# A change to a kernel

A Trainium2 kernel in raw Bass. Each change is traced through the code before it is run; then its result is given, and at the end why.

## The inputs

From the reference program:

~~~python
D_MODEL = 1024
BATCH = 1
SEQ = 2048
DEPTH = 1
EPS = 1e-6
NEG_INF = -1e30
ATTN_HEADS = 8
ATTN_KV_HEADS = 2
ATTN_HEAD_DIM = 64
ATTN_WIDTH = ATTN_HEADS * ATTN_HEAD_DIM
ATTN_KV_WIDTH = ATTN_KV_HEADS * ATTN_HEAD_DIM
WINDOW = 128
BLOCK = 128
NUM_BUCKETS = 32
MAX_DISTANCE = 128
GLA_HEADS = 4
GLA_KEY_DIM = 64
GLA_VALUE_DIM = 128
GLA_KEY_WIDTH = GLA_HEADS * GLA_KEY_DIM
GLA_WIDTH = GLA_HEADS * GLA_VALUE_DIM
GLA_GATE_RANK = 16
GLA_GATE_NORMALIZER = 16.0
GLA_CHUNK = 64
MIX_WIDTH = ATTN_WIDTH + GLA_WIDTH
SPLIT_SIZES = (ATTN_WIDTH, ATTN_KV_WIDTH, ATTN_KV_WIDTH, ATTN_WIDTH,
               GLA_KEY_WIDTH, GLA_KEY_WIDTH, GLA_WIDTH, GLA_WIDTH, GLA_GATE_RANK)
N_IN = sum(SPLIT_SIZES)
kernel_name = "hybrid_swa_sink_gla_parallel_heads"
_drawn_inputs = setup_inputs
def setup_inputs(seed: int = 0) -> dict:
    key = jax.random.key(seed)
    ks = jax.random.split(key, 11)
    nrm = jax.random.normal
    return {
        "x": nrm(ks[0], (BATCH, SEQ, D_MODEL), jnp.float32),
        "norm_gain": 1.0 + 0.01 * nrm(ks[1], (DEPTH, D_MODEL), jnp.float32),
        "w_in": nrm(ks[2], (DEPTH, D_MODEL, N_IN), jnp.float32) * D_MODEL ** -0.5,
        "w_gate_up": nrm(ks[3], (DEPTH, GLA_GATE_RANK, GLA_KEY_WIDTH), jnp.float32) * GLA_GATE_RANK ** -0.5,
        "b_gate": 0.1 * nrm(ks[4], (DEPTH, GLA_KEY_WIDTH), jnp.float32),
        "rel_bias": 0.1 * nrm(ks[5], (NUM_BUCKETS, ATTN_HEADS), jnp.float32),
        "sinks": 0.5 * nrm(ks[6], (DEPTH, ATTN_HEADS), jnp.float32),
        "gla_norm_gain": 1.0 + 0.01 * nrm(ks[7], (DEPTH, GLA_VALUE_DIM), jnp.float32),
        "w_out": nrm(ks[8], (DEPTH, MIX_WIDTH, D_MODEL), jnp.float32) * MIX_WIDTH ** -0.5,
        "final_norm_gain": 1.0 + 0.01 * nrm(ks[9], (D_MODEL,), jnp.float32),
    }
def setup_inputs(seed=0):
    import zlib
    import numpy as np
    out = dict(_drawn_inputs(seed))
    spreads = {}
    factors = {'norm_gain': 6.528,
     'b_gate': 3.321,
     'rel_bias': 8.0,
     'sinks': 8.0,
     'gla_norm_gain': 8.0,
     'final_norm_gain': 5.703}
    for name, (base, spread) in spreads.items():
        noise = np.random.default_rng([zlib.crc32(name.encode()), seed]).standard_normal(out[name].shape)
        drawn = base * np.exp(spread * noise) if base else spread * noise
        out[name] = __import__('jax').numpy.asarray(drawn.astype(out[name].dtype))
    for name, factor in factors.items():
        out[name] = (out[name] * factor).astype(out[name].dtype)
    return out
~~~

## The kernel

This version passes the check below. Parts that the changes do not touch are left out, as marked.

~~~python
from contextlib import ExitStack
import numpy as np
import concourse.bass as bass
from concourse import mybir
F32 = mybir.dt.float32
F32R = mybir.dt.float32r
BF16 = mybir.dt.bfloat16
ALU = mybir.AluOpType
ACT = mybir.ActivationFunctionType
P = 128
D = 1024
S = 2048
T = S // P
KT = D // P
EPS = 1e-6
NEG = -1e30
AH, AKV, AD = 8, 2, 64
AG = AH // AKV
AW, AKW = AH * AD, AKV * AD
NUM_BUCKETS, MAX_DISTANCE, WINDOW = 32, 128, 128
GH, GK, GV, GR, GC = 4, 64, 128, 16, 64
GKW, GW = GH * GK, GH * GV
GATE_NORM = 16.0
C_Q, C_KV = 0, AW
C_ZA = C_KV + 2 * AKW
C_QK = C_ZA + AW
C_V = C_QK + 2 * GKW
C_ZG = C_V + GW
C_R = C_ZG + GW
N_IN = C_R + GR
HALF = KT // 2
NW = 512
G_ZA, G_ZG, G_KV, G_Q, G_QK, G_V, G_OUT0, G_OUT1 = range(8)
G_COLS = ((C_ZA, AW), (C_ZG, GW), (C_KV, 2 * AKW), (C_Q, AW), (C_QK, 2 * GKW), (C_V, GW), (0, NW), (NW, NW))
# ... lines 35 to 73 left out
def is_t(t, n):
    return isinstance(t, int) and t == n
# ... lines 76 to 83 left out
def hybrid_block(nc, x, norm_gain, w_in, w_gate_up, b_gate, rel_bias, sinks, gla_norm_gain, w_out,
# ... lines 85 to 87 left out
    w_in_k = w_in.rearrange("l (k p) n -> (l p) k n", p=P)
    w_out_h = w_out.rearrange("l (h d) n -> (l d) h n", d=AD)
    w_out_k = w_out.rearrange("l (k p) n -> (l p) k n", p=P)
    mix_dram = nc.dram_tensor("mix_scratch", (T, P, D), F32).ap()
    ht_dram = nc.dram_tensor("ht_scratch", (T, P, 2 * KT * P), F32).ap()
    line_dram = nc.dram_tensor("bias_lines", (AH, P, 3 * P), F32)
    with ExitStack() as ctx:
        def sb(name, shape, dt=F32):
            return ctx.enter_context(nc.sbuf_tensor(name, shape, dt))
        def bank(name):
            return ctx.enter_context(nc.psum_tensor(name, [P, 512], F32))
        def sem(name):
            return ctx.enter_context(nc.semaphore(name))
        w_block = [sb(f"w_block{i}", [P, 2, KT, NW], F32R) for i in range(3)]
        xb = sb("xb", [P, 2, D])
        ht = sb("ht", [P, 2, 2, KT, P], F32R)
# ... lines 104 to 110 stand in the diff
        half = sb("half", [P, AH])
# ... lines 112 to 120 stand in the diff
        sinkd = sb("sinkd", [P, AH])
        esink = sb("esink", [P, AH])
        psum_row = sb("psum_row", [P, AH])
        den = sb("den", [P, AH])
        rden = sb("rden", [P, AH])
        rel_t = sb("rel_t", [AH, NUM_BUCKETS])
        x_loaded = [sem(f"x_loaded{i}") for i in range(2)]
        const_loaded = sem("const_loaded")
# ... lines 129 to 134 left out
        bias_loaded = sem("bias_loaded")
        bias_widened = sem("bias_widened")
# ... lines 137 to 142 stand in the diff
        w_r_lo = sem("w_r_lo")
        ss_ready = sem("ss_ready")
# ... lines 145 to 152 left out
        def hold(eng):
            eng.sem_inc(held, 1)
# ... lines 155 to 158 left out
        def rstd_x(pool, n, slot):
            pool.wait_ge(ss_ready, n + 1)
            hold(pool)
            nc.gpsimd.tensor_scalar(ms[:, slot:slot + 1], ss[:, slot:slot + 1], 1.0 / D, EPS,
                                    ALU.mult, ALU.add).then_inc(ms_ready, 1)
# ... lines 164 to 166 left out
        def scale_x(dve, n, slot):
            dve.wait_ge(rstd_ready, n + 1)
            nc.vector.tensor_scalar(xb[:, slot, :], xb[:, slot, :], rstd[:, slot:slot + 1], None,
                                    ALU.mult).then_inc(h_ready, 1)
# ... lines 171 to 174 left out
        def load_raw(sp, g, i):
            c0, n = G_COLS[g]
# ... lines 177 to 186 left out
            src = w_out_k if g >= G_OUT0 else w_in_k
            pieces = n // (2 * AKW)
            if g >= G_OUT0 and i < 2:
                for r in range(2):
                    for kv in range(AKV):
                        sp.dma_start(raw_pair(g, i)[AD * kv:AD * kv + AD, pieces * r:pieces * r + pieces, :],
                                     w_out_h[:, AG * kv + 2 * i + r, c0:c0 + n]
                                     .rearrange("p (c n) -> p c n", n=2 * AKW)).then_inc(loaded, 16)
                return
            for r in range(2):
                sp.dma_start(raw_pair(g, i)[:, pieces * r:pieces * r + pieces, :],
                             src[:, 2 * i + r, c0:c0 + n].rearrange("p (c n) -> p c n", n=2 * AKW))\
                  .then_inc(loaded, 16)
# ... lines 200 to 206 stand in the diff
                gain = gla_gain_col[:, 0:1] if kt >= HALF else 1.0
            return raw, dst, gain
        def split_hi(act, g, kts):
            for kt in kts:
                raw, dst, gain = split_views(g, kt)
# ... lines 212 to 219 left out
                nc.scalar.activation(dst[:, 0], raw, ACT.Copy, scale=gain).then_inc(w_hi, 1)
        def split_lo(dve, g, kts):
            for kt in kts:
                raw, dst, gain = split_views(g, kt)
# ... lines 224 to 240 stand in the diff
        tp = [bank(f"tp{i}") for i in range(3)]
        sc = [bank(f"sc{i}") for i in range(2)]
        oa = bank("oa")
# ... lines 244 to 250 stand in the diff
            bias = sba("bias", [P, AH, 3 * P])
            q_s = sba("q_s", [P, AW])
            q2t = sba("q2t", [P, AH, P], F32R)
            k_s = sba("k_s", [P, AKV, 2, AD])
            k2t = sba("k2t", [P, 2, 2, AKV, P], F32R)
            va = sba("va", [P, 2, AKV, AD])
            gate_a = sba("gate_a", [P, 2, AW])
            gate_s = sba("gate_s", [P, AG, AKV, AD])
            gate_t = sba("gate_t", [P, AW])
            gate_g = sba("gate_g", [P, 2, GW])
            mixa = sba("mixa", [P, 2, AW])
# ... lines 262 to 269 left out
            oa_filled = sem("oa_filled")
# ... lines 271 to 282 left out
            gate_scaled = sem("gate_scaled")
# ... lines 284 to 291 left out
                eng.wait_ge(tp_drained[a_bank(k)], a_prior(t, k) + 1)
        with ExitStack() as pb:
            def sbb(name, shape, dt=F32):
                return pb.enter_context(nc.sbuf_tensor(name, shape, dt))
            w_out1 = sbb("w_out1", [P, 2, KT, NW], F32R)
            yb = sbb("yb", [P, 2, D])
            mix = sbb("mix", [P, D])
            mix_t = sbb("mix_t", [P, 2, KT, P], F32R)
            gain_row = sbb("gain_row", [P, D])
            scan_mask = sbb("scan_mask", [P, 2 * P])
            qk = sbb("qk", [P, 2 * GKW])
            vb = sbb("vb", [P, GW])
            l_b = sbb("l_b", [P, 2 * P])
            ls_b = sbb("ls_b", [P, 2 * P])
            b_b = sbb("b_b", [P, 2, 2, GC])
            bl = sbb("bl", [P, 2, 2, 2])
            e_up = sbb("e_up", [P, 2, P])
            e_dn = sbb("e_dn", [P, 2, P])
            q_dec = sbb("q_dec", [P, 2, P])
            k_dec = sbb("k_dec", [P, 2, P])
            k_tok = sbb("k_tok", [P, 2, P])
            a_t = sbb("a_t", [P, 2, 2, P])
            state = sbb("state", [P, 2, GV])
            state_x = sbb("state_x", [P, 2, GV])
            junk_y = sbb("junk_y", [P, D], BF16)
            junk_g = sbb("junk_g", [P, GH, GV], BF16)
            fsum = sbb("fsum", [P, 2])
            fexp = sbb("fexp", [P, 2])
            ss4 = sbb("ss4", [P, GH])
            ms4 = sbb("ms4", [P, GH])
            rs4 = sbb("rs4", [P, GH])
            ssy = sbb("ssy", [P, 2])
            msy = sbb("msy", [P, 2])
            rsy = sbb("rsy", [P, 2])
            rb = tp[2]
# ... lines 327 to 330 left out
            mix_g = mix[:, AW:D].rearrange("p (j o v) -> p o j v", o=2, v=GV)
            u_b = at[0][:, 256:512].rearrange("p (j v) -> p j v", v=GV)
            b_acc_filled = sem("b_acc_filled")
            b_acc_drained = [sem(f"b_acc_drained{i}") for i in range(2)]
# ... lines 335 to 340 stand in the diff
            b_scanned = sem("b_scanned")
            bl_ready = sem("bl_ready")
# ... lines 343 to 375 left out
        w_home = (w_block[0], w_block[1], w_kv, w_block[2], w_block[0], w_block[1], w_block[2], w_out1)
        with nc.Block() as block:
            @block.sync
            def _(sp):
                sp.dma_start(xb[:, 0, :], x_t[0]).then_inc(x_loaded[0], 16)
                sp.dma_start(gain_col[:], norm_gain.rearrange("l (k p) -> (l p) k", p=P),
# ... lines 382 to 385 left out
                sp.dma_start(rel_t[:], rel_bias.rearrange("b h -> h b"),
                             allow_slow_non_contiguous=True).then_inc(const_loaded, 16)
                sp.dma_start(sink[:], sinks[0].partition_broadcast(P)).then_inc(const_loaded, 16)
# ... lines 389 to 396 stand in the diff
                sp.wait_ge(tp_filled, 2)
                sp.dma_start(xb[:, 0, :], x_t[2]).then_inc(x_loaded[0], 16)
                sp.wait_ge(line_set, 2 + len(runs))
                sp.dma_start(line_dram.ap(), line.unsqueeze(1).to_broadcast((AH, P, 3 * P))).then_inc(line_stored, 16)
                sp.wait_ge(line_stored, 16)
                for h in range(AH):
# ... lines 403 to 409 stand in the diff
                    if not is_t(t, 0):
                        settle(sp)
# ... lines 412 to 415 left out
                    sp.dma_start(mix_dram[t, :, AW:D], gate_g[:, p, :]).then_inc(gate_stored, 16)
                    if not (isinstance(t, int) and t == 0):
# ... lines 418 to 420 left out
                    if not (isinstance(t, int) and t > T - 3):
# ... lines 422 to 451 left out
                def step(t, p):
# ... lines 453 to 462 left out
                    if not is_t(t, 0):
# ... lines 464 to 466 left out
                        if not is_t(t, 1):
# ... lines 468 to 485 left out
            def _(pool):
                nc.gpsimd.memset(half[:], -0.5).then_inc(const_set, 1)
                nc.gpsimd.memset(ident[:], 0.0).then_inc(ident_set, 1)
                pool.wait_ge(ident_set, 1)
                nc.gpsimd.affine_select(out=ident[:], in_=ident[:], compare_op=ALU.not_equal,
                                        fill=1.0, base=0, pattern=[[-1, P]],
# ... lines 492 to 498 stand in the diff
                                            ALU.add).then_inc(line_set, 1)
                def add_one(t, j):
                    pool.wait_ge(e_ready, 2 * t + (j + 1))
                    hold(pool)
                    nc.gpsimd.tensor_scalar(ez[:, j, :], ez[:, j, :], 1.0, None, ALU.add)\
                        .then_inc(e1_ready, 1)
                def step(t, p):
                    first = isinstance(t, int) and t == 0
                    second = is_t(t, 1)
                    tail = isinstance(t, int) and t == T
                    if not tail:
# ... lines 510 to 515 left out
                        if is_t(t, 1):
# ... lines 517 to 521 left out
                        nc.gpsimd.tensor_tensor(gate_a[:, p, :], ez[:, 2, :], ez[:, 0, :], ALU.mult)\
# ... lines 523 to 525 left out
                    if not first:
# ... lines 527 to 531 left out
                        nc.gpsimd.tensor_tensor(
                            gate_s[:, :, :, :].rearrange("p i g d -> p g i d"),
                            gate_a[:, 1 - p, :].rearrange("p (g i d) -> p g i d", g=AKV, d=AD),
                            rden[:, :].rearrange("p (g i) -> p g i", g=AKV).unsqueeze(3)
                            .to_broadcast((P, AKV, AG, AD)), ALU.mult).then_inc(gate_scaled, 1)
                    if not tail:
                        pool.wait_ge(rec_ready, 4 * t + 4)
                        pool.wait_ge(acc_drained[1], 2 * t + 1)
                        if not (isinstance(t, int) and t < 2):
                            pool.wait_ge(gate_stored, 16 * t - 16)
                        nc.gpsimd.tensor_tensor(gate_g[:, p, :], ez[:, 3, :], ez[:, 1, :], ALU.mult)\
                            .then_inc(gate_ready, 1)
                steps(pool, step)
                pass_a_done(pool)
                nc.gpsimd.memset(state_x[:], 0.0).then_inc(b_set, 1)
                nc.gpsimd.memset(bl[:], 0.0).then_inc(b_set, 1)
                nc.gpsimd.memset(scan_mask[:], 1.0).then_inc(b_set, 1)
                pool.wait_ge(b_set, 3)
# ... lines 550 to 555 stand in the diff
                        nc.gpsimd.affine_select(
                            out=a_t[:], in_=a_t[:], compare_op=ALU.is_ge, fill=0.0, base=0,
                            pattern=[[0, 2], [0, 2], [1, P]], channel_multiplier=-1).then_inc(at_masked, 1)
                    if not (isinstance(t, int) and t < 2):
                        scale_y(t, p)
                    if not is_t(t, 0):
                        pool.wait_ge(ss4_ready, 4 * t)
                        hold(pool)
                        nc.gpsimd.tensor_scalar(ms4[:], ss4[:], 1.0 / GV, EPS, ALU.mult, ALU.add)\
# ... lines 565 to 570 left out
                        g = mix[:, AW:D].rearrange("p (h v) -> p h v", v=GV)
                        nc.gpsimd.tensor_tensor(g, g, rs4[:, :].unsqueeze(2).to_broadcast((P, GH, GV)),
                                                ALU.mult).then_inc(mixg_scaled, 1)
                def scale_y(t, p):
                    pool.wait_ge(ssy_ready, t - 1)
                    hold(pool)
                    nc.gpsimd.tensor_scalar(msy[:, p:p + 1], ssy[:, p:p + 1], 1.0 / D, EPS,
                                            ALU.mult, ALU.add).then_inc(msy_ready, 1)
# ... lines 579 to 584 left out
            def _(act):
# ... lines 586 to 588 left out
                def h_part_hi(t, k, slot):
                    if k == 0 and not (isinstance(t, int) and t < 2):
                        act.wait_ge(ht_stored[slot], 8 * t - (0 if slot else 8))
                    act.wait_ge(tp_filled, a_filled(t, 6 + k))
                    nc.scalar.activation(ht[:, slot, 0, HALF * k:HALF * k + HALF, :],
                                         tp[a_bank(6 + k)][:, :].rearrange("p (k c) -> p k c", c=P),
                                         ACT.Copy).then_inc(h_hi, 1)
                split_hi(act, G_ZA, range(2))
                for j in range(2):
                    act.wait_ge(tp_filled, j + 1)
                    nc.scalar.activation(ht[:, 0, 0, HALF * j:HALF * j + HALF, :],
                                         tp[j][:, :].rearrange("p (k c) -> p k c", c=P),
                                         ACT.Copy).then_inc(h_hi, 1)
                split_hi(act, G_ZA, range(2, KT))
# ... lines 603 to 609 stand in the diff
                    tail = isinstance(t, int) and t == T
                    cols = P if second else 2 * P
                    if not tail:
                        square_x(act, t + 1, 1 - p, 8 * t + (16 if p == 0 else 24))
                    if not first:
                        act.wait_ge(tp_filled, a_filled(t, 0))
                        for odd in range(2):
                            rows, heads, src = q_views(odd)
                            nc.scalar.activation(q2t[rows, heads, :], src, ACT.Copy).then_inc(q_hi, 1)
                    def exp_z(j):
# ... lines 620 to 622 left out
                        nc.scalar.activation(ez[:, j, :], acc[j][:, :], ACT.Exp, scale=-1.0)\
                            .then_inc(e_ready, 1)
                        nc.scalar.activation(ez[:, 2 + j, :], acc[j][:, :], ACT.Copy)\
# ... lines 626 to 632 left out
                    def probs_t_out(j):
                        act.wait_ge(tp_filled, a_filled(t, 1 + j))
                        b = a_bank(1 + j)
                        src = tp[b][:, :].rearrange("p (h s c) -> p h s c", h=2, s=2)
                        nc.scalar.activation(probs_t[:, 2 * j:2 * j + 2, 0:cols // P, :], src[:, :, 0:cols // P, :],
                                             ACT.Copy).then_inc(tp_drained[b], 1)
                    last = isinstance(t, int) and t == T - 1
                    if not tail:
# ... lines 641 to 646 stand in the diff
                        split_hi(act, G_V, range(4, 8))
                    if not first:
# ... lines 649 to 666 left out
                    if not first:
# ... lines 668 to 670 left out
                        nc.scalar.activation(gate_t[:], tp[a_bank(5)][:, :], ACT.Copy)\
                            .then_inc(tp_drained[a_bank(5)], 1)
                    if not tail:
# ... lines 674 to 676 left out
                        nc.scalar.activation(k2t[:, 0, p, :, :], tp[a_bank(8)][:, 0:AKV * P].rearrange(
                            "p (h c) -> p h c", h=AKV), ACT.Copy).then_inc(k_hi, 1)
                        act.wait_ge(acc_filled, 4 * t + 4)
                        if not first:
# ... lines 681 to 688 stand in the diff
                pass_a_done(act)
                def hi_part(t, k, dst, counter):
                    act.wait_ge(b_tp_filled, b_filled(t, k))
                    nc.scalar.activation(dst, tp[k % 2][:, :].rearrange("p (k c) -> p k c", c=P),
                                         ACT.Copy).then_inc(counter, 1)
                def mix_hi_part(t):
                    act.wait_ge(mix_loaded, 16 * t)
                    if not is_t(t, 1):
                        act.wait_ge(b_acc_filled, acc_use(t - 1, 3) + 1)
                    nc.scalar.activation(mix_t[:, 0, 0:HALF, :], mix[:, 0:AW].rearrange(
                        "p (k c) -> p k c", c=P), ACT.Copy).then_inc(mix_hi, 1)
                def square_y(t, p):
                    act.wait_ge(b_acc_drained[1], acc_prior(t - 1, 3) + 1)
                    nc.scalar.activation(junk_y[:], yb[:, p, :], ACT.Square,
                                         accum_out=ssy[:, p:p + 1]).then_inc(ssy_ready, 1)
                def step(t, p):
                    first, tail = is_t(t, 0), is_t(t, T)
                    if not (isinstance(t, int) and (t < 2 or t == T)):
# ... lines 707 to 709 left out
                    if not first:
                        act.wait_ge(at_filled, t)
                        nc.scalar.activation(a_t[:, 0, :, :], at[0][:, 0:2 * P].rearrange(
                            "p (j c) -> p j c", c=P), ACT.Copy)
                        nc.scalar.activation(a_t[:, 1, :, :], at[1][:, 0:2 * P].rearrange(
                            "p (j c) -> p j c", c=P), ACT.Copy).then_inc(at_copied, 1)
# ... lines 716 to 720 left out
                    if not tail:
                        act.wait_ge(b_acc_filled, acc_use(t, 0) + 1)
                        nc.scalar.activation(qk[:, 0:GKW], acc[0][:, 0:GKW], ACT.Copy,
                                             scale=GK ** -0.5)
                        nc.scalar.activation(qk[:, GKW:], acc[0][:, GKW:], ACT.Copy)\
                            .then_inc(b_acc_drained[0], 1)
                        act.wait_ge(r_filled, 2 * t + 2)
# ... lines 728 to 732 left out
                        nc.scalar.activation(l_b[:], l_b[:], ACT.Exp, scale=-1.0).then_inc(l_ready, 1)
# ... lines 734 to 746 left out
                    if not tail:
# ... lines 748 to 755 left out
                        nc.scalar.activation(vb[:], acc[1][:, :], ACT.Copy).then_inc(b_acc_drained[1], 1)
# ... lines 757 to 760 left out
                    if not tail:
                        act.wait_ge(b_tp_filled, b_filled(t, 3))
                        nc.scalar.activation(k_tok[:], tp[1][:, 0:2 * P].rearrange(
                            "p (j c) -> p j c", c=P), ACT.Copy).then_inc(b_tp_drained[1], 1)
# ... lines 765 to 767 left out
            def _(dve):
# ... lines 769 to 772 left out
                for j in range(2):
                    dve.wait_ge(h_hi, j + 1)
                    nc.vector.tensor_tensor(ht[:, 0, 1, HALF * j:HALF * j + HALF, :],
                                            tp[j][:, :].rearrange("p (k c) -> p k c", c=P),
                                            ht[:, 0, 0, HALF * j:HALF * j + HALF, :].bitcast(F32),
                                            ALU.subtract).then_inc(tp_drained[j], 1)
                split_lo(dve, G_ZA, range(2, KT))
                split_lo(dve, G_ZG, range(KT))
                def step(t, p):
# ... lines 782 to 785 left out
                    def bias_max(h0):
                        for h in range(h0, h0 + 4):
                            dve.wait_ge(sc_filled, 4 * t + (h // 2 - 3))
                            hold(dve)
                            b = (h // 2) % 2
                            src = sc[b][:, (h % 2) * 2 * P:(h % 2) * 2 * P + cols]
                            last = nc.vector.tensor_tensor_reduce(
                                probs[:, h, 0:cols], src, bias[:, h, p * P:p * P + cols], 1.0, sink[:, h:h + 1],
# ... lines 794 to 798 left out
                        nc.vector.tensor_scalar(nmx[:, h0:h0 + 4], mx[:, h0:h0 + 4], -1.0, None,
                                                ALU.mult).then_inc(nmx_ready, 1)
# ... lines 801 to 804 left out
                    def probs_t_out(j):
                        dve.wait_ge(tp_filled, a_filled(t, 1 + j))
                        b = a_bank(1 + j)
                        src = tp[b][:, :].rearrange("p (h s c) -> p h s c", h=2, s=2)
                        nc.vector.tensor_copy(probs_t[:, 2 * j:2 * j + 2, 0:cols // P, :],
                                              src[:, :, 0:cols // P, :]).then_inc(tp_drained[b], 1)
                    if not tail:
# ... lines 812 to 818 stand in the diff
                        for odd in range(2):
                            rows, heads, src = q_views(odd)
                            other = slice(AD - AD * odd, 2 * AD - AD * odd)
                            last = nc.vector.tensor_tensor(q2t[other, heads, :], src,
                                                           q2t[rows, heads, :].bitcast(F32), ALU.subtract)
# ... lines 824 to 856 left out
                    if not tail:
# ... lines 858 to 860 left out
                        if not first:
                            dve.wait_ge(tp_filled, a_filled(t, 0))
# ... lines 863 to 868 stand in the diff
                            "p (h d) -> p h d", d=AD)).then_inc(acc_drained[0], 1)
                    if not first:
# ... lines 871 to 874 left out
                        nc.vector.tensor_tensor(mixa[:, 1 - p, :], oa[:, :], gate_t[:],
                                                ALU.mult).then_inc(mixa_ready, 1)
                    if not tail:
                        for k in range(2):
                            dve.wait_ge(h_hi, 2 * t + (3 + k))
                            nc.vector.tensor_tensor(
                                ht[:, 1 - p, 1, HALF * k:HALF * k + HALF, :],
                                tp[a_bank(6 + k)][:, :].rearrange("p (k c) -> p k c", c=P),
                                ht[:, 1 - p, 0, HALF * k:HALF * k + HALF, :].bitcast(F32),
                                ALU.subtract).then_inc(tp_drained[a_bank(6 + k)], 1)
# ... lines 885 to 890 left out
                        nc.vector.tensor_tensor(k2t[:, 1, p, :, :], tp[a_bank(8)][:, 0:AKV * P].rearrange(
                            "p (h c) -> p h c", h=AKV), k2t[:, 0, p, :, :].bitcast(F32), ALU.subtract)\
# ... lines 893 to 900 stand in the diff
                pass_a_done(dve)
                dve.wait_ge(b_set, 4)
                def lo_part(t, k, dst, hi, counter, count):
                    dve.wait_ge(counter, count)
                    nc.vector.tensor_tensor(dst, tp[k % 2][:, :].rearrange("p (k c) -> p k c", c=P),
                                            hi.bitcast(F32), ALU.subtract).then_inc(b_tp_drained[k % 2], 1)
                def mix_lo_part(t):
                    dve.wait_ge(mix_hi, 2 * t - 1)
                    nc.vector.tensor_tensor(mix_t[:, 1, 0:HALF, :], mix[:, 0:AW].rearrange(
                        "p (k c) -> p k c", c=P), mix_t[:, 0, 0:HALF, :].bitcast(F32), ALU.subtract)\
                        .then_inc(mix_lo, 1)
                def finish(t, p):
                    if is_t(t, 2):
                        dve.wait_ge(gain_loaded_b, 16)
                    dve.wait_ge(rsy_ready, t - 1)
                    nc.vector.scalar_tensor_tensor(out=yb[:, p, :], in0=yb[:, p, :], scalar=rsy[:, p:p + 1],
                                                   in1=gain_row[:], op0=ALU.mult, op1=ALU.mult)\
                        .then_inc(y_scaled, 1)
                def step(t, p):
                    first, tail = is_t(t, 0), is_t(t, T)
                    if tail:
                        mix_lo_part(t)
                    if not (isinstance(t, int) and t < 2):
# ... lines 924 to 931 left out
                    if not tail:
# ... lines 933 to 939 left out
                        nc.vector.tensor_tensor_scan(
                            b_b[:].rearrange("p j c i -> p (j c i)"), scan_mask[:], ls_b[:], 0.0,
                            ALU.mult, ALU.add).then_inc(b_scanned, 1)
# ... lines 943 to 947 left out
                        nc.vector.tensor_tensor(b_b[:, :, 0, :], b_b[:, :, 0, :],
                                                bl[:, p, :, 0:1].to_broadcast((P, 2, GC)),
                                                ALU.subtract).then_inc(b_mid, 1)
                    if not first:
                        dve.wait_ge(o_filled, t)
                    if not tail:
# ... lines 954 to 956 left out
                        for j in range(2):
                            nc.vector.tensor_scalar(state[:, j, :], state_x[:, j, :], fexp[:, j:j + 1], None,
                                                    ALU.mult).then_inc(state_ready, 1)
# ... lines 960 to 967 left out
                    if not tail:
# ... lines 969 to 972 left out
                        nc.vector.tensor_tensor(k_dec[:], tp[0][:, 2 * P:4 * P].rearrange(
                            "p (j c) -> p j c", c=P), e_dn[:], ALU.mult).then_inc(b_tp_drained[0], 1)
                    if is_t(t, 1):
                        split_lo(dve, G_OUT1, range(HALF, KT))
                    if not first:
                        for g in range(2):
# ... lines 979 to 982 left out
                            nc.vector.tensor_tensor(half_y, acc[g][:, :], half_y, ALU.add)\
# ... lines 984 to 987 left out
            def _(pe):
                def h_transposes(t, k, slot, xslot):
                    b = a_bank(6 + k)
                    for c in range(4):
                        kt = HALF * k + c
                        last = nc.tensor.transpose(tp[b][:, c * P:(c + 1) * P],
                                                   xb[:, xslot, kt * P:(kt + 1) * P], ident[:])
                    last.then_inc(tp_filled, 1)
                def project_b(b, g, p, kts, unsplit):
                    for kt in kts:
                        if unsplit:
                            pe.wait_ge(w_lo, split_count(g, kt))
                        for i, (a, w) in enumerate(((0, 0), (0, 1), (1, 0))):
                            last = nc.tensor.matmul(acc[b][:, :], ht[:, p, a, kt, :],
                                                    w_home[g][:, w, kt, :],
# ... lines 1003 to 1005 left out
                def gate_product(t):
                    pe.wait_ge(rt_copied, t + 1)
                    for j in range(2):
# ... lines 1009 to 1020 stand in the diff
                    for c in range(4):
                        kt = HALF * j + c
                        last = nc.tensor.transpose(tp[j][:, c * P:(c + 1) * P],
                                                   xb[:, 0, kt * P:(kt + 1) * P], ident[:])
                    last.then_inc(tp_filled, 1)
                def step(t, p):
                    first = isinstance(t, int) and t == 0
# ... lines 1028 to 1040 stand in the diff
                                                            start=(kt == 0 and i == 0),
                                                            stop=(kt == KT - 1 and i == 2))
                        if 1 in halves:
                            last.then_inc(acc_filled, 1)
                    def q_transposes():
# ... lines 1046 to 1048 left out
                        for c in range(4):
                            last = nc.tensor.transpose(tp[b][:, c * P:(c + 1) * P],
                                                       q_s[:, c * P:(c + 1) * P], ident[:])
# ... lines 1052 to 1091 left out
                    def gate_transposes():
                        b = a_bank(5)
                        pe.wait_ge(tp_drained[b], a_prior(t, 5))
                        pe.wait_ge(gate_scaled, t)
                        for i in range(AG):
                            last = nc.tensor.transpose(tp[b][:, i * P:(i + 1) * P],
                                                       gate_s[:, i, :, :].rearrange("p g d -> p (g d)"),
                                                       ident[:])
                        last.then_inc(tp_filled, 1)
                    if tail:
# ... lines 1102 to 1111 left out
                        probs_transposes(1)
                        project_b(1, G_V, 0, range(HALF, KT), True)
# ... lines 1114 to 1121 stand in the diff
                        return
                    if first:
# ... lines 1124 to 1141 left out
                    project(G_KV, (0,))
# ... lines 1143 to 1145 left out
                    project(G_KV, (1,))
# ... lines 1147 to 1163 left out
                def step(t, p):
                    first, second, tail = is_t(t, 0), is_t(t, 1), is_t(t, T)
# ... lines 1166 to 1168 left out
                    def output(g, kts, at=t):
                        if 0 in kts:
                            acc_free(2 + g, at)
                        for kt in kts:
                            if second:
                                pe.wait_ge(w_lo, split_count(G_OUT0 + g, kt))
                            for i, (a, w) in enumerate(((0, 0), (0, 1), (1, 0))):
                                last = nc.tensor.matmul(acc[g][:, :], mix_t[:, a, kt, :],
                                                        w_home[G_OUT0 + g][:, w, kt, :],
# ... lines 1178 to 1186 left out
                    if not tail:
                        if not (first or second):
# ... lines 1189 to 1195 stand in the diff
                            pe.wait_ge(x_state, t - 1)
                            pe.wait_ge(at_copied, t - 1)
# ... lines 1198 to 1223 left out
                    if not first:
# ... lines 1225 to 1228 left out
                        for h in range(GH):
                            rows = slice(GK * (h % 2), GK * (h % 2) + GK)
                            dst = o_b[h % 2][:, h // 2, :]
# ... lines 1232 to 1243 left out
                    if not first:
                        tp_free(1)
                        pe.wait_ge(mix_ready, t)
                        for c in range(HALF):
                            last = nc.tensor.transpose(tp[1][:, c * P:(c + 1) * P],
                                                       mix[:, AW + c * P:AW + (c + 1) * P], ident[:])
                        last.then_inc(b_tp_filled, 1)
                    if not tail:
                        tp_free(2)
                        acc_data(pe, t, 0)
                        for c in range(4):
                            last = nc.tensor.transpose(tp[0][:, c * P:(c + 1) * P],
                                                       qk[:, c * P:(c + 1) * P], ident[:])
# ... lines 1257 to 1263 left out
                    if first:
                        pe.wait_ge(ht_loaded[1], 16)
# ... lines 1266 to 1272 stand in the diff
                        for j in range(2):
                            last = nc.tensor.transpose(tp[1][:, j * P:(j + 1) * P], k_dec[:, j, :], ident[:])
# ... lines 1275 to 1277 left out
                    elif not (first or is_t(t, T - 1)):
                        output(1, range(KT))
                steps(pe, step)
_INS = ["x", "norm_gain", "w_in", "w_gate_up", "b_gate", "rel_bias", "sinks", "gla_norm_gain", "w_out",
        "final_norm_gain"]
def kernel(**inputs):
# ... lines 1284 to 1294 left out
    args.append(nc.dram_tensor("out_0_dram", (1, S, D), F32, kind="ExternalOutput").ap())
# ... lines 1296 to 1298 left out
~~~

## The check

Each version is built for the chip and then run in the instruction-level simulator with its race detector on. The run must end, and the outputs must be finite and agree with the reference within bounds. A version can fail by a data race, a semaphore race, a deadlock, NaN or inf, wrong values, a read of memory that it has not written, or a refusal by the build. The simulator fills memory that was never written with NaN and refuses most reads of bytes that still belong to an earlier tile. The race detector takes semaphore waits and drains, with what follows from them, as order. Queue order serves between TensorE's matmuls and transposes, except in the row-tile case below; on another engine it does not order a compute instruction's write after an earlier compute instruction's read, whatever the distance. It also counts as data races, when nothing orders them, two engines on one PSUM bank and 32-partition quadrant, reads included; two matmuls from different row tiles of one tiling mode into one bank and quadrant; and two Pool instructions in which different Q7 cores both read or both write the same 16 partitions, the cores being counted from each operand's start partition. A wait on an engine's compute instruction covers its earlier compute instructions. Most reads of SBUF or PSUM bytes last written under another tensor's name are refused, padding included.

## Change 1, to the kernel above

~~~diff
--- before.py
+++ after.py
@@ -104,7 +104,6 @@
         junk = sb("junk", [P, D], BF16)
         ez = sb("ez", [P, 4, AW])
         raw_out = ez[:, :, :].rearrange("p (i m) (c n) -> p i (m c) n", i=2, n=2 * AKW)
-        stage_r = sb("stage_r", [P, KT, GR])
         ident = sb("ident", [P, P])
         gain_col = sb("gain_col", [P, KT])
         gla_gain_col = sb("gla_gain_col", [P, 1])
@@ -112,9 +111,11 @@
         ss = sb("ss", [P, 2])
         ms = sb("ms", [P, 2])
         rstd = sb("rstd", [P, 2])
-        w_r = sb("w_r", [P, KT, 2 * GR], F32R)
-        r_t = sb("r_t", [2 * GR + 1, P])
-        w_up = sb("w_up", [2 * GR + 1, GKW])
+        r_all = sb("r_all", [P, T, GR])
+        stage_r = r_all[:, T - KT:T, :]
+        r_in = sb("r_in", [P, 2, GR])
+        r_t = sb("r_t", [GR + 1, P])
+        w_up = sb("w_up", [GR + 1, GKW])
         sink = sb("sink", [P, AH])
         mx = sb("mx", [P, AH])
         nmx = sb("nmx", [P, AH])
@@ -137,6 +138,7 @@
         raw_loaded = [sem(f"raw_loaded{i}") for i in range(HALF)]
         raw_out_loaded = [sem(f"raw_out_loaded{i}") for i in range(2)]
         raw_r_loaded = sem("raw_r_loaded")
+        r_gained = sem("r_gained")
         w_hi = sem("w_hi")
         w_lo = sem("w_lo")
         w_r_hi = sem("w_r_hi")
@@ -200,7 +202,7 @@
         def split_views(g, kt):
             pieces = G_COLS[g][1] // (2 * AKW)
             raw = raw_pair(g, kt // 2)[:, pieces * (kt % 2):pieces * (kt % 2) + pieces, :]
-            dst = w_home[g][:, :, kt, :].rearrange("p s (c n) -> p s c n", n=2 * AKW)
+            dst = w_home[g][:, :, kt, 0:G_COLS[g][1]].rearrange("p s (c n) -> p s c n", n=2 * AKW)
             if g < G_OUT0:
                 gain = gain_col[:, kt:kt + 1]
             else:
@@ -224,17 +226,17 @@
                 dve.wait_ge(w_hi, split_count(g, kt))
                 nc.vector.scalar_tensor_tensor(out=dst[:, 1], in0=raw, scalar=gain, in1=dst[:, 0].bitcast(F32),
                                                op0=ALU.mult, op1=ALU.subtract).then_inc(w_lo, 1)
+        def gain_r():
+            nc.vector.wait_ge(raw_r_loaded, 16)
+            nc.vector.tensor_tensor(stage_r, stage_r, gain_col[:, :].unsqueeze(2).to_broadcast((P, KT, GR)),
+                                    ALU.mult).then_inc(r_gained, 1)
         def split_r_hi():
-            nc.scalar.wait_ge(raw_r_loaded, 16)
-            for kt in range(KT):
-                nc.scalar.activation(w_r[:, kt, 0:GR], stage_r[:, kt, :], ACT.Copy,
-                                     scale=gain_col[:, kt:kt + 1]).then_inc(w_r_hi, 1)
+            nc.scalar.wait_ge(r_gained, 1)
+            nc.scalar.activation(w_kv[:, 0, :, 2 * AKW:], stage_r, ACT.Copy).then_inc(w_r_hi, 1)
         def split_r_lo():
-            for kt in range(KT):
-                nc.vector.wait_ge(w_r_hi, kt + 1)
-                nc.vector.scalar_tensor_tensor(
-                    out=w_r[:, kt, GR:], in0=stage_r[:, kt, :], scalar=gain_col[:, kt:kt + 1],
-                    in1=w_r[:, kt, 0:GR].bitcast(F32), op0=ALU.mult, op1=ALU.subtract).then_inc(w_r_lo, 1)
+            nc.vector.wait_ge(w_r_hi, 1)
+            nc.vector.tensor_tensor(w_kv[:, 1, :, 2 * AKW:], stage_r, w_kv[:, 0, :, 2 * AKW:].bitcast(F32),
+                                    ALU.subtract).then_inc(w_r_lo, 1)
         def ht_bytes(slot):
             return ht[:, slot].rearrange("p s k c -> p (s k c)").bitcast(F32)
         acc = [bank(f"acc{i}") for i in range(2)]
@@ -244,7 +246,7 @@
         with ExitStack() as pa:
             def sba(name, shape, dt=F32):
                 return pa.enter_context(nc.sbuf_tensor(name, shape, dt))
-            w_kv = sba("w_kv", [P, 2, KT, 2 * AKW], F32R)
+            w_kv = sba("w_kv", [P, 2, KT, 2 * AKW + GR], F32R)
             raw_w = sba("raw_w", [P, HALF, 4, 2 * AKW])
             probs = sba("probs", [P, AH, 2 * P])
             probs_t = sba("probs_t", [P, AH, 2, P])
@@ -335,6 +337,7 @@
             b_tp_filled = sem("b_tp_filled")
             b_tp_drained = [sem(f"b_tp_drained{i}") for i in range(2)]
             r_filled = sem("r_filled")
+            r_moved = sem("r_moved")
             rt_copied = sem("rt_copied")
             l_ready = sem("l_ready")
             ls_ready = sem("ls_ready")
@@ -389,8 +392,8 @@
                 sp.dma_start(gla_gain_col[:], gla_norm_gain.rearrange("l v -> v l"),
                              allow_slow_non_contiguous=True).then_inc(const_loaded, 16)
                 sp.dma_start(w_up[0:GR, :], w_gate_up[0]).then_inc(const_loaded, 16)
-                sp.dma_start(w_up[GR:2 * GR, :], w_gate_up[0]).then_inc(const_loaded, 16)
-                sp.dma_start(w_up[2 * GR:, :], b_gate).then_inc(const_loaded, 16)
+                sp.dma_start(w_up[GR:, :], b_gate).then_inc(const_loaded, 16)
+                sp.dma_start(stage_r, w_in_k[:, :, C_R:N_IN]).then_inc(raw_r_loaded, 16)
                 for g in (G_ZG, G_KV, G_Q):
                     for i in range(HALF):
                         load_raw(sp, g, i)
@@ -403,7 +406,6 @@
                     sp.dma_start(bias[:, h, 0:2 * P],
                                  bass.AP(line_dram, h * P * 3 * P + P - 1, [[3 * P - 1, P], [1, 2 * P]]))\
                       .then_inc(bias_loaded, 16)
-                sp.dma_start(stage_r[:], w_in_k[:, :, C_R:N_IN]).then_inc(raw_r_loaded, 16)
                 for i in range(HALF):
                     load_raw(sp, G_QK, i)
                 def step(t, p, index):
@@ -492,7 +494,7 @@
                                         channel_multiplier=1).then_inc(ident_set, 1)
                 nc.gpsimd.memset(r_t[:], 1.0).then_inc(const_set, 1)
                 rstd_x(pool, 0, 0)
-                pool.wait_ge(const_loaded, 96)
+                pool.wait_ge(const_loaded, 80)
                 pool.wait_ge(line_set, 2)
                 for a, b, k in runs:
                     nc.gpsimd.tensor_scalar(line[:, a:b], zline[:, 0:b - a], rel_t[:, k:k + 1], None,
@@ -550,6 +552,10 @@
                 nc.gpsimd.memset(scan_mask[:].rearrange("p (c j) -> p c j", j=GC)[:, :, 0:1], 0.0)\
                     .then_inc(b_set, 1)
                 def step(t, p):
+                    if not (isinstance(t, int) and t in (0, T - 1, T)):
+                        pool.wait_ge(rt_copied, t)
+                        hold(pool)
+                        nc.gpsimd.tensor_copy(r_in[:, 1 - p, :], r_all[:, t + 1, :]).then_inc(r_moved, 1)
                     if not is_t(t, 0):
                         pool.wait_ge(at_copied, t)
                         hold(pool)
@@ -603,7 +609,7 @@
                 split_hi(act, G_ZG, range(KT))
                 def r_out(t):
                     act.wait_ge(r_filled, 2 * t + 1)
-                    nc.scalar.activation(r_t[0:2 * GR, :], rb[0:2 * GR, 0:P], ACT.Copy).then_inc(rt_copied, 1)
+                    nc.scalar.activation(r_t[0:GR, :], rb[0:GR, 0:P], ACT.Copy).then_inc(rt_copied, 1)
                 def step(t, p):
                     first = isinstance(t, int) and t == 0
                     second = isinstance(t, int) and t == 1
@@ -641,6 +647,7 @@
                         exp_z(0)
                     if first:
                         split_hi(act, G_KV, range(KT))
+                        split_r_hi()
                     if last:
                         split_hi(act, G_QK, range(2))
                     if tail:
@@ -681,8 +688,6 @@
                             act.wait_ge(tp_filled, a_filled(t, 0))
                         nc.scalar.activation(q_s[:], acc[1][:, :], ACT.Copy, scale=AD ** -0.5)\
                             .then_inc(acc_drained[1], 1)
-                    if is_t(t, T - 2):
-                        split_r_hi()
                     if last:
                         split_hi(act, G_V, range(4))
                 steps(act, step)
@@ -812,7 +817,9 @@
                         scale_x(dve, t + 1, 1 - p)
                     last_tile = isinstance(t, int) and t == T - 1
                     if first:
+                        gain_r()
                         split_lo(dve, G_KV, range(KT))
+                        split_r_lo()
                         split_lo(dve, G_Q, range(KT))
                     if not first:
                         dve.wait_ge(q_hi, 2 * t)
@@ -863,6 +870,7 @@
                         for c in range(2):
                             nc.vector.tensor_copy(k_s[:, :, c, :], acc[0][:, 0:AKW].rearrange(
                                 "p (h d) -> p h d", d=AD))
+                        nc.vector.tensor_copy(r_all[:, t, :], acc[0][:, 2 * AKW:2 * AKW + GR])
                         if not first:
                             dve.wait_ge(oa_filled, t)
                         nc.vector.tensor_copy(va[:, p, :, :], acc[0][:, AKW:2 * AKW].rearrange(
@@ -893,8 +901,6 @@
                             .then_inc(tp_drained[a_bank(8)], 1)
                     if second:
                         dve.wait_ge(bias_widened, 1)
-                    if is_t(t, T - 2):
-                        split_r_lo()
                     if last_tile:
                         split_lo(dve, G_V, range(4))
                 steps(dve, step)
@@ -1009,12 +1015,9 @@
                         last = nc.tensor.matmul(rb[:, 256 + j * P:256 + (j + 1) * P],
                                                 w_up[:, j * P:(j + 1) * P], r_t[:], start=True, stop=True)
                     last.then_inc(r_filled, 1)
-                def project_r(p):
-                    for kt in range(KT):
-                        for s in range(2):
-                            last = nc.tensor.matmul(rb[0:2 * GR, 0:P], w_r[:, kt, :], ht[:, p, s, kt, :],
-                                                    start=(kt == 0 and s == 0), stop=(kt == KT - 1 and s == 1))
-                    last.then_inc(r_filled, 1)
+                def transpose_r(t, p):
+                    src = r_all[:, t, :] if is_t(t, 0) or is_t(t, 1) else r_in[:, p, :]
+                    nc.tensor.transpose(rb[0:GR, 0:P], src, ident[:]).then_inc(r_filled, 1)
                 pe.wait_ge(ident_set, 2)
                 pe.wait_ge(h_ready, 1)
                 for j in range(2):
@@ -1028,13 +1031,15 @@
                     second = isinstance(t, int) and t == 1
                     tail = isinstance(t, int) and t == T
                     def project(g, halves):
-                        b, n = g % 2, G_COLS[g][1]
+                        b, n = g % 2, G_COLS[g][1] + (GR if g == G_KV else 0)
                         if 0 in halves and not (first and g < 2):
                             pe.wait_ge(acc_drained[b], 2 * t + g // 2)
                         for half_ in halves:
                             for kt in range(HALF * half_, HALF * half_ + HALF):
                                 if first:
                                     pe.wait_ge(w_lo, split_count(g, kt))
+                                if first and g == G_KV and kt == 0:
+                                    pe.wait_ge(w_r_lo, 1)
                                 hi, lo = ht[:, p, 0, kt, :], ht[:, p, 1, kt, :]
                                 for i, (a, w) in enumerate(((hi, 0), (hi, 1), (lo, 0))):
                                     last = nc.tensor.matmul(acc[b][:, 0:n], a, w_home[g][:, w, kt, :],
@@ -1114,8 +1119,7 @@
                         probs_transposes(2)
                         probs_transposes(3)
                         pe.wait_ge(tp_drained[2], 3 * T)
-                        pe.wait_ge(w_r_lo, KT)
-                        project_r(0)
+                        transpose_r(0, 0)
                         attend()
                         gate_product(0)
                         gate_transposes()
@@ -1189,7 +1193,8 @@
                             pe.wait_ge(ht_loaded[p], 8 * t + (0 if p == 0 else 8))
                         if not (first or second):
                             pe.wait_ge(ls_ready, t)
-                            project_r(p)
+                            pe.wait_ge(r_moved, t - 1)
+                            transpose_r(t, p)
                     if not first:
                         b_data(pe, t - 1, 2)
                         if not second:
@@ -1266,7 +1271,7 @@
                         pe.wait_ge(b_acc_drained[0], 1)
                         project_b(0, G_QK, 1, range(HALF), False)
                         pe.wait_ge(ls_ready, 1)
-                        project_r(1)
+                        transpose_r(1, 1)
                     if not tail:
                         tp_free(3)
                         b_data(pe, t, 2)
~~~

### Trace

1. Hunks in order.
- `stage_r` [P,8,16] and `w_r` go; `r_all` [P,16,16], its view `stage_r = r_all[:, T - KT:T, :]` (tiles 8..15) and `r_in` [P,2,16] come. `r_t` and `w_up` shrink from 33 to 17 rows.
- New semaphore `r_gained`; `split_views` slices the home to the group's width.
- `gain_r` is added; `split_r_hi` and `split_r_lo` become one instruction each, writing `w_kv` columns 256:272.
- `w_kv` widens to 272 columns; new semaphore `r_moved`.
- SP drops one `w_up` load and moves the `stage_r` load early; the Pool wait on `const_loaded` becomes 80.
- Pool pass B copies `r_all[:, t + 1, :]` to `r_in[:, 1 - p, :]`.
- ACT `r_out` copies 16 rows; the splits move from step T-2 to step 0.
- DVE copies `acc[0]` columns 256:272 to `r_all[:, t, :]`.
- PE replaces `project_r` by `transpose_r`; `project` for G_KV is 272 wide and waits `w_r_lo` once.

2. Space. Shared part, with small tensors rounded to 32 bytes: `w_block` 98304, `xb` 8192, `ht` 16384, `junk` 2048, `ez` 8192, `ident` 512, `r_all` 1024, `r_in` 128, `r_t` 512, `w_up` 1024, small ones 576: 136896. Pass A: `w_kv` 17408, `raw_w` 16384, `probs` and `probs_t` 16384, `bias` 12288, `q_s` 2048, `q2t` 4096, `k_s` 1024, `k2t` 4096, `va` 1024, `gate_a` 4096, `gate_s` and `gate_t` 4096, `gate_g` 4096, `mixa` 4096: 91136. The total is 228032 against 229376 active. The earlier version stood at 227392, already above the 208 KiB that remains after the descriptor scratch, so that reserve cannot be what bounds this kernel. Growth is 640 bytes and at most 1344 remain. Pass B shrinks by 384. No overflow on the printed lines.

3. Constants. Visible loads on `const_loaded`: `rel_t`, `sink`, `gla_gain_col` and three `w_up` pieces, which is 6 × 16 = 96. With one gone the sum is 80, matching the new wait. Row 16 of `w_up` receives `b_gate`; row 16 of `r_t` keeps the memset 1.0 because `r_out` writes rows 0:16. Both operands of `gate_product` have 17 rows. The gate formerly added two 16-row halves through a doubled `w_up`; now `r` is already summed.

4. Step 0 splits. SP loads `stage_r` and raises `raw_r_loaded` to 16; `gain_r` waits for it. `gain_col` reaches DVE by the `w_hi` waits of the G_ZA split, whose ACT producers read the same column. ACT waits `r_gained` 1 and writes the high half; DVE waits `w_r_hi` 1, which also orders its read of `stage_r` after its own `gain_r`. Can ACT and DVE lock? ACT stops at `r_gained` after `split_hi(act, G_KV, range(KT))`. DVE reaches `gain_r` after `scale_x` for tile 1, fed by `square_x`, which ACT issues earlier in the step. `gain_r` precedes any KV wait on DVE. The hidden Pool lines before the `rstd` work are an unseen link; nothing printed makes them need a later ACT instruction.

5. Home and product. For G_KV the view is `w_kv[:, :, kt, 0:256]`, so `(c n)` with n=256 gives c=1. Columns 256:272 are filled by the new splits for both halves and all 8 kt under the name `w_kv`. PE waits `w_r_lo` 1 before kt=0 in the first trip. The output `acc[0][:, 0:272]` is 1088 bytes, inside a 2 KiB bank, and the three products hi·hi, hi·lo, lo·hi cover 272 columns under one `start`. Precision stays at the split level used for K and V.

6. Draining. The new copy into `r_all[:, t, :]` sits before the `va` copy that raises `acc_drained[0]`; a wait on an engine's compute instruction covers its earlier compute instructions, so PE cannot overwrite bank 0 too soon. At t=0 and t=7 tiles 0 and 7 do not touch `stage_r`; at t=8 the write covers the first piece of it. Is that a write after an earlier DVE read with only queue order? `split_r_lo` raises `w_r_lo`, PE waits on it, then raises `acc_filled`, on which the DVE drain depends. ACT's read is ordered by `w_r_hi`. The overlap is closed for 8..15.

7. Dynamic index. In the middle trips t is not a Python int, so DVE writes and Pool reads `r_all` at a register-held offset. The skill's "PSUM — Partial Sum Buffer" records VectorE outputs at register-held offsets running; here the target is fp32 SBUF, a multiple of 64 bytes in. Bounds: Pool reads t+1 for t = 1..14, at most 15; T-1 and T are skipped as ints. PE needs no such address, since it reads `r_in[:, p, :]` with a static p.

8. `r_in` hand-off. Pool step 1 waits `rt_copied` 1 and writes slot 0 from tile 2, `r_moved` 1; PE step 2 waits `r_moved` 1 and reads slot 0. Pool step 7 waits `rt_copied` 7, so tiles 0..6 have been transposed, and rewrites slot 0, last read for tile 6; PE step 8 waits 7. Pool step 14 writes slot 1 from tile 15, and PE step 15 waits 14. Each reuse is ordered PE, `r_filled`, ACT, `rt_copied`, Pool. Tiles 0 and 1 are read from `r_all` directly: tile 0 after the `acc_drained[0]` waits of later projections, tile 1 in pass B.

9. Could the hand-off block? PE at step t needs Pool's first instruction of step t-1. Pool's preceding step needs products of PE steps up to t-2 and ACT work on them. Pool's wait `rt_copied` t-1 needs the transpose of tile t-2. No arc returns to PE step t. Pool's read of tiles 2..15 depends on `pass_a_done(pool)`, whose body is left out; the same call must already order Pool's writes of `state_x` over pass A memory.

10. Transpose. `r_all` or `r_in` [128,16] with `ident` gives [16,128] in `rb[0:GR, 0:P]`, fp32, in `tp[2]`. The tail waits `tp_drained[2]` 3T; steps from 2 wait `ls_ready` t and tile 1 waits `ls_ready` 1, so ACT's gate read of that bank is over. `gate_product` waits `rt_copied` t+1 before writing the same bank, so ACT's read of `rb[0:16]` is also clear. The gate matmuls carry `start=True`, so status bits left by the transpose do not matter.

11. Removed block. The old `w_r_lo` wait of KT guarded only `w_r`, now gone. Dropping the `ht` reads removes a reader and opens no access.

12. Weighing: no printed access is left unordered. The riskiest is the write over `stage_r` at t=8, closed by `w_r_lo` through PE and `acc_filled`. Residual risks are the thin space margin and the hidden Pool lines. The forecast is a pass.

Verdict before the run: it passes the check (chance of passing: 77 in 100).

### Result

The version failed with a data race.

~~~text
RaceCondition: Single-core race (core 0)
WRITE(yb) without proper synchronization with prior op WRITE(raw_w) that updates raw_loaded3 to 224, but this WRITE only waited on raw_loaded3 >= 192. Both are SDMA packets (numbered per (queue, engine) ring, over the whole run, in the order their producers registered them): prior is packets on HWDGE queue of SP (qSPDynamicHW) engines 0,1,2,3,4,5,6,7,8,9,10,11,12,13,14,15 (#139 on engine 0); current is packets on HWDGE queue of SP (qSPDynamicHW) engines 0,1,2,3,4,5,6,7,8,9,10,11,12,13,14,15 (#149 on engine 0): same ring (engine 0), but no packet from #139 up to (not including) #149 carries DMB [cut]
Prior Instruction I-318 :  SP DMACopy out=[dt.float32@raw_w_set+3584:[[4096, 128], [1, 512]]] in=[dt.float32@in_w_out_dram_set+917504:[[1024, 128], [1, 512]]] queue=qSPDynamicHW mode=Copy oob_is_err=True cce_op=AluOpType.bypass single_packet=False ant_dge_precooked=True  update:S[raw_loaded3]+=16
Current Instruction I-332 :  SP DMACopy wait:S[oa_filled]>=16 out=[dt.float32@yb_set:[[2048, 128], [1, 1024]]] in=[dt.float32@in_x_dram_set:[[1024, 128], [1, 1024]]] queue=qSPDynamicHW mode=Copy oob_is_err=True cce_op=AluOpType.bypass single_packet=False ant_dge_precooked=True  update:S[y_loaded0]+=16
~~~

## Trying a fix

The message says that the SP load of `x` into `yb` waited for `raw_loaded3` 192, while the prior load of `w_out` into `raw_w` raises it to 224, the seventh group's second piece (7 × 32). That piece fills elements 3584 to 4095. Its text is cut after "DMB". Counted from the start of either pass, `w_out1` ends and `yb` starts at 32768. `raw_w` used to end there too, at 16384 + 16384. Widening `w_kv` by `GR` adds 2 × 8 × 16 × 4 = 1024 bytes, so `raw_w` now ends at 33792, under `yb`. Step 2 summed sizes without comparing these addresses. A repair can put `yb` past `raw_w` again. A wait would also have to cover the splits' reads; 1024 reserved bytes before `yb` restore the former overlaps of it and all later pass B tensors.

~~~diff
--- before.py
+++ after.py
@@ -297,4 +297,5 @@
                 return pb.enter_context(nc.sbuf_tensor(name, shape, dt))
             w_out1 = sbb("w_out1", [P, 2, KT, NW], F32R)
+            sbb("w_kv_gap", [P, 2, KT, GR])
             yb = sbb("yb", [P, 2, D])
             mix = sbb("mix", [P, D])
~~~

`yb` moves to 33792 and covers exactly `probs`, as in the passing version; the later tensors follow with the same shift. Nothing accesses the reserved bytes. Pass B's printed tensors come to about 78 KB, well below pass A's 91136 bytes, so the peak stays. `w_out1` still covers most of `raw_w`, shifted by 1024 bytes, and its left-out splits are one risk. A fault in the new pass B hand-off, hidden until now, is the other. A pass is likely. Chance of passing: 82 in 100.

The patched version passed the check.

The pass confirms the overlap cure; the patched version was not run on a chip. The patch cures the fault by placement: no wait is added, and the whole change stays. It gives up 1024 bytes of pass B, below the pass A peak. "Nothing accesses the reserved bytes" holds for pass B's own tensors alone: among pass A's tensors the end of `raw_w` lies there. The line that loads `yb` and parts of the splits are left out; that the restored overlaps are ordered rests on the run.

## Why change 1 failed

The rule stands in the message, and the Trainium skill's page "DMA: Bandwidth & Descriptors" agrees: the writes of two DMAs on one queue are not ordered without a completion wait, so a later write may land before an earlier one. A chip could therefore lose part of x or of the raw `w_out` weights (not run). Before the change no wait was needed here, because `w_out1` covered `w_kv` and `raw_w` exactly.

The trace in hindsight. Step 2 is incomplete. It added "`w_kv` 17408, `raw_w` 16384" for a capacity total and wrote "No overflow", as if growth mattered only at the limit. Its totals (136896, 91136, 228032) recount correctly.

Step 9 came near, with `state_x` "over pass A memory", but leaned on `pass_a_done(pool)` and asked nothing about SP loads, which begin pass B data early. Step 5 checked the widened `w_kv` for contents, PE's wait on `w_r_lo` and bank size, but not for addresses. Step 12's "no printed access is left unordered" passes over the load into `yb`: its line is left out, but the printed definitions put `yb` over the end of `raw_w`, and this was never examined. Its forecast of a pass is false. The `r_in`, `stage_r` and bank hand-offs in steps 6, 8 and 10 hold in the patched version, which keeps them and passes.

To carry over. When a tensor grows in one of two scopes that reuse the same memory, compute both scopes' offsets and check each new overlap, especially for DMA loads issued early under a wait chosen for the old neighbour.
